# A change to a kernel

A Trainium2 kernel in raw Bass. Each change is traced through the code before it is run; then its result is given, and at the end why.

## The inputs

From the reference program:

~~~python
D_MODEL = 1024
BATCH = 1
SEQ = 512
DEPTH = 4
DEC_BATCH = 8
DEC_SEQ = 1
PAST_LEN = 256
PAGE_SIZE = 128
N_MIXERS = 3
N_A = (DEPTH + 2) // 3
N_B = (DEPTH + 1) // 3
N_C = DEPTH // 3
HG_HEADS = 8
HG_DK = 128
HG_DV = D_MODEL // HG_HEADS
HG_F = HG_HEADS * HG_DK
HG_CHUNK = 32
HG_IN = 2 * HG_F + 2 * D_MODEL
AT_HEADS = 8
AT_DH = D_MODEL // AT_HEADS
IDX_HEADS = 8
IDX_DIM = 64
TOPK_MAX = 256
Q_BLOCK = 128
REL_BUCKETS = 32
REL_MAX_DIST = 128
DSA_IN = 3 * AT_HEADS * AT_DH + IDX_HEADS * IDX_DIM + IDX_DIM + IDX_HEADS
NEG_BIG = -1e30
S5_GROUP = 16
S5_GROUPS = D_MODEL // S5_GROUP
S5_STATE = 64
S5_DT_MIN = 1e-3
S5_DT_MAX = 1e-1
FFN_HIDDEN = 4 * D_MODEL
DN_ALPHA = (2 * DEPTH) ** 0.25
DN_BETA = (8 * DEPTH) ** -0.25
LN_EPS = 1e-5
RMS_EPS = 1e-6
kernel_name = 'hgrn2_dsa_s5_hybrid_decode_step'
~~~

The reference program's inputs, by name, type and shape:

~~~text
x_prompt: float32 [1, 512, 1024]
x_sample: float32 [8, 1, 1024]
state_hgrn: float32 [2, 8, 8, 128, 128]
cache_k: float32 [1, 20, 128, 8, 128]
cache_v: float32 [1, 20, 128, 8, 128]
cache_kidx: float32 [1, 20, 128, 64]
page_table: int32 [8, 2]
state_s5_re: float32 [1, 8, 64, 64]
state_s5_im: float32 [1, 8, 64, 64]
hg_w_in: float32 [2, 1024, 4096]
hg_lb: float32 [4, 1024]
hg_gnorm: float32 [2, 1024]
hg_w_out: float32 [2, 1024, 1024]
dsa_w_in: float32 [1, 1024, 3656]
dsa_kln_g: float32 [1, 64]
dsa_kln_b: float32 [1, 64]
dsa_w_out: float32 [1, 1024, 1024]
rel_bias: float32 [32, 8]
s5_a_re: float32 [1, 64, 64]
s5_a_im: float32 [1, 64, 64]
s5_log_dt: float32 [1, 64]
s5_b_re: float32 [1, 64, 64, 16]
s5_b_im: float32 [1, 64, 64, 16]
s5_c_re: float32 [1, 64, 16, 64]
s5_c_im: float32 [1, 64, 16, 64]
s5_d: float32 [1, 1024]
s5_w_glu: float32 [1, 1024, 2048]
s5_b_glu: float32 [1, 2048]
ln_mix_g: float32 [4, 1024]
ln_mix_b: float32 [4, 1024]
mlp_w1: float32 [4, 1024, 4096]
mlp_w2: float32 [4, 4096, 1024]
ln_ffn_g: float32 [4, 1024]
ln_ffn_b: float32 [4, 1024]
~~~

## The kernel

This version passes the check below. Parts that the changes do not touch are left out, as marked.

~~~python
import math
from contextlib import ExitStack
import numpy as np
import concourse.bass as bass
from concourse import mybir
F32 = mybir.dt.float32
F32R = mybir.dt.float32r
I32 = mybir.dt.int32
U8 = mybir.dt.uint8
ALU = mybir.AluOpType
ACT = mybir.ActivationFunctionType
AX = mybir.AxisListType
P = 128
D = 1024
KT = D // P
NP_ = 512
NS = 8
N = NP_ + NS
NH2 = N // 2
TB = NP_ // P
# ... lines 21 to 24 left out
HEADS = 8
# ... lines 26 to 28 left out
DH = 128
IH = 8
IDX_DIM = 64
PAST = 256
SK = PAST + 1
HN = HEADS * NS
PSEL = 128
SSEL = SK // 4
REL = 32
ROW = 640
NPOOL = 20
NEG = -1e30
# ... lines 41 to 43 left out
SPL = 4
AHEAD = SPL - 1
# ... lines 46 to 58 left out
class Chain:
    def __init__(self, eng, sem):
        self.eng, self.sem, self.n, self.at = eng, sem, 0, None
    def mark(self, ins):
        ins.then_inc(self.sem, 1)
        self.n += 1
    def wait(self):
        self.eng.wait_ge(self.sem, self.n if self.at is None else self.at + self.n)
    def step(self, ins):
        self.mark(ins)
        self.wait()
# ... lines 70 to 76 left out
def trunk(nc, I, O, kinds=KINDS):
    ctx = ExitStack()
    def sb(name, shape, dt=F32, c=ctx):
        return c.enter_context(nc.sbuf_tensor(name, shape, dt))
    def sem(name):
        return ctx.enter_context(nc.semaphore(name))
# ... lines 83 to 89 left out
    lw = sb("lw", [P, 8, N])
    rsum, rsq, mean, rstd = lw[:, 0, :], lw[:, 1, :], lw[:, 4, :], lw[:, 5, :]
    ident = sb("ident", [P, P])
# ... lines 93 to 96 left out
    eps = sb("eps", [P, 2])
# ... lines 98 to 103 left out
    ones = sb("ones", [P, P], F32, c)
# ... lines 105 to 111 left out
    ctx.enter_context(nc.sbuf_tensor("dsa_consts", [P, 3, P], F32))
# ... lines 113 to 130 left out
    mixB = sb("mixB", [P, KT, N], F32, c)
    vtk = sb("vtk", [P, TB, HEADS, P], F32, c)
    qi = sb("qi", [P, 4, N], F32, c)
    sc = sb("sc", [P, TB, NP_], F32, c)
    pg = sb("pg", [P, 2, 2, D], F32, c)
    bsm = sb("bsm", [P, 12, SK + 3], F32, c)
    relb = sb("relb", [REL, HEADS + HN], F32, c)
    oh_p = sb("oh_p", [REL, ROW + SK], F32, c)
# ... lines 139 to 154 left out
    lwf, rf = (a[:].rearrange("p a n -> p (a n)") for a in (lw, r))
# ... lines 156 to 160 left out
    t0s = rf[:, 3 * D:3 * D + NP_].rearrange("p (t n) -> p t n", n=P)
    yg = rf[:, 3 * D + NP_:4 * D].rearrange("p (t b) -> p t b", b=NB)
    irep = ident[0:32, 0:32]
    di = s5v[0:32].rearrange("p a t -> p (a t)")[:, 8 * S5T:12 * S5T].rearrange("p (t c) -> p t c", c=32)
    braw = rf[:, 3 * D:4 * D].rearrange("p (a t c) -> p a t c", a=2, c=16)
# ... lines 166 to 175 stand in the diff
    ot = lw[:, 3, :]
    osq = lw[:, 4, :]
    orstd = lw[:, 5, :]
    sgg = lw[:, 6, :]
    eb = lw[:, 7, :]
    def both(l, m, changed):
        v = qk[:, l, :, :]
        step = list(v.ap)[0]
        off, hop = (m, NP_ - m) if changed else (0, NP_ + m)
# ... lines 185 to 190 left out
    lp = ctx.enter_context(nc.psum_tensor("lp", [P, 4, 512], F32))
    mb = ctx.enter_context(nc.psum_tensor("mb", [P, 4, 512], F32))
    raw_loaded = [sem(f"raw_loaded{i}") for i in range(RAW)]
    w_high, w_low, w_low_dve, chunk_done = sem("w_high"), sem("w_low"), sem("w_low_dve"), sem("chunk_done")
    tile_out = sem("tile_out")
# ... lines 196 to 198 left out
    norm_ready, x_ready, xh_ready, xl_ready = sem("norm_ready"), sem("x_ready"), sem("xh_ready"), sem("xl_ready")
# ... lines 200 to 203 left out
    stored = sem("stored")
    zeroed = sem("zeroed")
    mix_ready = sem("mix_ready")
    gates, gated, f_ready, lvl_ready, lvl_kept = sem("gates"), sem("gated"), sem("f_ready"), sem("lvl_ready"), sem("lvl_kept")
    tok_ready, tok_copied, att_ready, att_merged = sem("tok_ready"), sem("tok_copied"), sem("att_ready"), sem("att_merged")
    upd_ready, states_ready, vz_ready, su_ready = sem("upd_ready"), sem("states_ready"), sem("vz_ready"), sem("su_ready")
    sf_ready, snew_ready, o_ready, so_ready = sem("sf_ready"), sem("snew_ready"), sem("o_ready"), sem("so_ready")
    ot_ready, osq_ready, ms_ready, orstd_ready = sem("ot_ready"), sem("osq_ready"), sem("ms_ready"), sem("orstd_ready")
    s0_loaded, s0_stored = ([sem(f"s0_{a}{b}") for b in range(2)] for a in ("loaded", "stored"))
    st_stored = sem("st_stored")
    (ki_raw, ki_stats, ki_var, ki_rstd, ki_norm, ki_ready, wi_psum, wi_ready, w3_ready, dot_ready, relu_done, score_added,
     kx_own, sdot_ready, srelu_done, s8_ready, s8_out, top_done, sneg_ready, b_loaded, rows_ready, rows_out, rows_stored,
     vtr_ready, vtr_out, pages_used, spsum, slog, sy_ready, sprod, sz_ready, sz_out, sl_ready, sexp, sp_ready, spt_ready,
     spt_out, sbc_out, log_ready, l_ready, exp_done, p_ready, ptr_ready, ptr_out, pv_ready, pv_out) = (
        sem("b_" + n) for n in
        """ki_raw ki_stats ki_var ki_rstd ki_norm ki_ready wi_psum wi_ready w3_ready dot_ready relu_done score_added
# ... lines 220 to 230 stand in the diff
        sem("s5_" + n) for n in
        """loaded dt arg mag red sin zeroed xp_ready xs_stored xr_samples p_built q_built
     trs_ready pt_out bd_ready s_ready s_free k_ready kd_added t0_out h_built y_done yg_ready ys_stored
     ys_loaded glu_done n_ready stored""".split())
    xr_loaded = [sem("s5_xr_loaded0"), sem("s5_xr_loaded1")]
# ... lines 236 to 242 stand in the diff
    sl = bsm[0:HN, 6, 0:SK]
    w3 = bsm[0:4, 7, 0:2 * NS * NS].rearrange("k (a n m) -> k a n m", a=2, n=NS)
    wi8 = bsm[0:4, 8, 0:2 * NS]
    ltok = bsm[:, 9, 0:P]
    sprodt = bsm[:, 9, P:P + HN]
    sptt = bsm[:, 10, 0:P]
    sdiag = bsm[0:HN, 10, P:P + HN]
    sbc = bsm[:, 11, 0:HN]
    rep8 = bsm[0:NS, 7, P:P + HN]
    oh4 = bsm[0:4, 7, P + HN:P + 2 * HN]
    vs8 = bsm[:, 8, 16:80].rearrange("p (h n) -> p h n", h=HEADS)
    wtk = bsm[:, 8, 80:112].rearrange("p (b h) -> p b h", h=IH)
    top8 = bsm[:, 8, 112:120]
    wwi = bsm[:, 8, 128:192].rearrange("p (k h) -> p k h", h=IH)
# ... lines 257 to 268 stand in the diff
                         mix=mixes))
        mixes += 1 if kind == 1 else 8
        occ[kind] += 1
# ... lines 272 to 277 left out
        before = sum(min(max(n - a, 0), b - a) for a, b in by_dve)
# ... lines 279 to 290 left out
        for first, end in zip(cuts, cuts[1:]):
# ... lines 292 to 307 left out
    def _(pool):
        link = Chain(pool, pool_link)
# ... lines 310 to 335 left out
        pool.memset(ones[:], 1.0).then_inc(consts_set, 1)
# ... lines 337 to 343 left out
        for y in plan:
# ... lines 345 to 348 left out
            if y["kind"] == 1:
                regs = {}
                def page(slot_ap, src, k, done):
# ... lines 352 to 361 stand in the diff
                    for g in range(2):
                        page(pg[:, u % 2, g, :], I["kpages"] if u < NS else I["vpages"], 2 * (u % NS) + g,
                             pg_loaded[u % 2])
                pool.wait_ge(pt_loaded, 16)
# ... lines 366 to 383 stand in the diff
                pool.wait_ge(x_ready, 16 * y["i"])
                pool.wait_ge(chunk_done, y["c"])
                pool.memset(xr[:, :, 0:NS], 0.0).then_inc(s5_zeroed, 1)
                pool.memset(xr[:, :, NS + NB:XW], 0.0).then_inc(s5_zeroed, 1)
                pool.memset(rf[:, 0:3 * D], 0.0).then_inc(s5_zeroed, 1)
# ... lines 389 to 426 left out
    def _(act):
        link = Chain(act, act_link)
# ... lines 429 to 432 left out
        def high_at(n):
            if n >= CHUNKS:
                return
            act.wait_ge(raw_loaded[n % RAW], 16 * (n // RAW + 1))
            if n >= SPL:
                act.wait_ge(chunk_done, n - SPL + 1)
            act.activation(wh[:, n % SPL, :], raw[:, n % RAW, :], ACT.Copy).then_inc(w_high, 1)
# ... lines 440 to 451 left out
        def finish_norm(ln, y, last):
# ... lines 453 to 457 left out
            for m in range(KT):
                act.wait_ge(norm_ready, 8 * ln + m + 1)
                act.activation(x[:, m, :], lw[:, 6 + m % 2, :], ACT.Identity, scale=lnp[:, kind, y["i"], m:m + 1],
                               bias=lnp[:, kind + 1, y["i"], m:m + 1]).then_inc(x_ready, 1)
# ... lines 462 to 481 left out
        for y in plan:
            ln = 2 * y["i"]
            c0, t0 = y["c"], y["t"]
            if y["kind"] == 0:
# ... lines 486 to 518 left out
                for h in range(HEADS + 1):
# ... lines 520 to 533 left out
                    for n in range(NS):
                        ins = act.activation(s0b[:, G % 2, n, :], s0b[:, G % 2, n, :], ACT.Copy,
                                             scale=fq[:, 4 * p, NP_ + n:NP_ + n + 1])
# ... lines 537 to 584 left out
            if y["kind"] == 1:
# ... lines 586 to 588 left out
                def copy_tile(c, dst, **kw):
                    act.wait_ge(chunk_done, c0 + c + 1)
                    T = t0 + c
                    act.activation(halves(dst), lp[:, 2 * (T % 2):2 * (T % 2) + 2, 0:NH2], ACT.Copy, **kw
                                   ).then_inc(tile_out, 1)
                def scores(u):
                    qb, h = IUNITS[u]
                    w = (qb + 1) * P
                    act.wait_ge(dot_ready, u + 1)
                    if u >= 2:
                        act.wait_ge(score_added, u - 1)
                    act.activation(rl[:, u % 2, 0:w], mb[:, u % 4, 0:w], ACT.Relu, scale=IDX_DIM ** -0.5
                                   ).then_inc(relu_done, 1)
                act.preload_act_table_set("natural_log_exp_and_others")
                act.wait_ge(tile_out, t0)
                high_at(c0 + AHEAD)
                copy_tile(0, kiT)
                act.wait_ge(tile_out, t0 + 1)
                act.activation(rl[:, 0, :], kiT, ACT.Square).then_inc(ki_raw, 1)
                for c in range(1, 5):
                    high_at(c0 + c + AHEAD)
# ... lines 610 to 617 stand in the diff
                        act.wait_ge(ki_ready, 1)
                        act.dma_start(O["kidxT"], kiT[0:IDX_DIM, :]).then_inc(kv_stored, 16)
                act.wait_ge(wi_psum, 1)
                act.activation(wtk[:, 1:TB, :], mb[:, 0, 0:3 * IH].rearrange("p (b h) -> p b h", h=IH), ACT.Copy,
                               scale=IH ** -0.5).then_inc(wi_ready, 1)
                act.activation(wi8, mb[0:4, 1, 0:2 * NS], ACT.Copy, scale=IH ** -0.5).then_inc(wi_ready, 1)
                act.wait_ge(rows_ready, 1)
                act.activation(rowb[:, 0:512], mb[0:HEADS, 2, :], ACT.Copy).then_inc(rows_out, 1)
                act.activation(rowb[:, 512:ROW], mb[0:HEADS, 3, 0:ROW - 512], ACT.Copy).then_inc(rows_out, 1)
                act.wait_ge(rows_out, 2)
                act.dma_start(bias_rows, rowb.unsqueeze(1).to_broadcast([HEADS, P, ROW])).then_inc(rows_stored, 16)
                def load_bias(h):
                    if h >= 2:
# ... lines 631 to 659 stand in the diff
                            act.dma_start(O["kT"], kT[:]).then_inc(kv_stored, 16)
                    else:
                        h = c - 21
                        if h >= 2:
                            act.wait_ge(vtr_ready, h - 1)
                            act.wait_ge(v_stored[h % 2], 16 * (h // 2))
# ... lines 666 to 705 stand in the diff
                tail, ttail = c0 + 29, t0 + 29
            if y["kind"] == 2:
                act.wait_ge(x_ready, 16 * y["i"])
                act.wait_ge(chunk_done, c0)
                for dst, src in ((s5v[:, 0:3, :], "s5_ab"), (braw, "s5_b"), (cc_, "s5_c"), (s5s[:], "s5_s"),
                                 (s5d[:], "s5_d"), (s5g[:], "s5_g")):
                    act.dma_start(dst, I[src]).then_inc(s5_loaded, 16)
                for k in range(KT):
                    act.activation(xp[:, k], x[:, k, 0:NP_].rearrange("p (b j) -> p j b", j=BLK), ACT.Copy).then_inc(xp_ready, 1)
# ... lines 715 to 718 left out
                act.activation(s5v[:, 2, :], s5v[:, 2, :], ACT.Exp).then_inc(s5_dt, 1)
                act.wait_ge(s5_arg, 1)
                act.activation(s5v[:, 12, :], s5v[:, 3, :], ACT.Exp, scale=float(BLK)).then_inc(s5_mag, 1)
# ... lines 722 to 739 left out
                def turned_out(k):
                    for g in range(2):
                        act.wait_ge(trs_ready, 2 * k + g + 1)
                        if k and g == 0:
                            act.wait_ge(s_ready, k)
                        act.activation(ptr[:, 2 * g:2 * g + 2].rearrange("p t a s -> p (t a s)"), lp[:, 3, :], ACT.Copy
                                       ).then_inc(pt_out, 1)
                    if k:
                        act.wait_ge(k_ready, k)
                    act.activation(bd, pn[:, :, :, 0, :], ACT.Copy).then_inc(bd_ready, 1)
# ... lines 750 to 799 left out
                for m in range(KT):
                    for a in range(2):
                        T = t0 + 2 * m + a
# ... lines 803 to 824 left out
            for half in range(2):
# ... lines 826 to 828 left out
                def hidden(i):
                    for c in range(4):
                        n = c1 + c + AHEAD
                        high(i * 4 + n, n % SPL, n % RAW, i * (4 // RAW) + n // RAW)
                        T = t1 + c
# ... lines 834 to 861 left out
    def _(dve):
        link = Chain(dve, dve_link)
# ... lines 864 to 929 left out
        for y in plan:
            ln = 2 * y["i"]
            c0, t0 = y["c"], y["t"]
            if y["kind"] == 0:
# ... lines 934 to 1005 left out
                    dve.wait_ge(gated, 2 * (G + 1))
                    dve.tensor_tensor(mixA[:, h, :], g_, orstd, ALU.mult).then_inc(mix_ready, 1)
# ... lines 1008 to 1020 stand in the diff
                                      wi8[:, a * NS:(a + 1) * NS].unsqueeze(2).to_broadcast([4, NS, NS]), ALU.mult
                                      ).then_inc(w3_ready, 1)
                for u, (qb, h) in enumerate(IUNITS):
                    w = (qb + 1) * P
                    wcol = wtk[:, qb, (h % 2) * 4 + h // 2:(h % 2) * 4 + h // 2 + 1]
                    dve.wait_ge(relu_done, u + 1)
                    if h:
                        dve.wait_ge(score_added, u)
                        ins = dve.scalar_tensor_tensor(sc[:, qb, 0:w], rl[:, u % 2, 0:w], wcol, sc[:, qb, 0:w],
                                                       ALU.mult, ALU.add)
# ... lines 1031 to 1041 stand in the diff
                    rows = a.shape[0]
                    for _ in range(k // 8):
                        link.step(dve.max(top8[0:rows, :], a))
                        link.step(dve.match_replace(a, top8[0:rows, :], a, TAKEN))
                    return dve.tensor_scalar(a, a, TAKEN / 2, NEG, ALU.is_gt, ALU.mult)
                dve.wait_ge(s8_out, 1)
                select(s8, SSEL).then_inc(sneg_ready, 1)
                dve.tensor_copy(sc[:, 0, 0:P], cmask[:]).then_inc(top_done, 1)
                for qb in range(1, TB):
                    link.step(dve.tensor_tensor(sc[:, qb, qb * P:(qb + 1) * P], sc[:, qb, qb * P:(qb + 1) * P], cmask[:], ALU.add))
                    select(sc[:, qb, 0:(qb + 1) * P], PSEL).then_inc(top_done, 1)
                dve.wait_ge(rows_stored, 16)
# ... lines 1054 to 1097 stand in the diff
                ar, ai, dt, mag, nr, den, ta, tb_, zr, zi, mag4 = (s5v[:, a, :] for a in (0, 1, 2, 3, 4, 5, 6, 7, 8, 9, 12))
                abr, abi = (apow[:, a, :, 1] for a in range(2))
                def mul(out, a, b):
                    link.mark(dve.tensor_tensor(out, a, b, ALU.mult))
# ... lines 1102 to 1199 left out
                def turn(k, out, src, cs):
                    tab = rot[:, cs, 4 * k:4 * k + 4, :].unsqueeze(2).to_broadcast([P, 4, 2, NB])
                    return dve.tensor_tensor(out, tab, src, ALU.mult)
# ... lines 1203 to 1272 left out
    def _(pe):
# ... lines 1274 to 1276 left out
        def chunk(low, slot, T, hi, lo, k0, start, stop, split=None, ks=range(KT)):
            if 0 in ks:
                pe.wait_ge(*low)
            for k in ks:
# ... lines 1281 to 1283 left out
                for half in range(2):
                    t = slice(half * NH2, (half + 1) * NH2)
                    first, last = start and k == 0, stop and k == KT - 1
# ... lines 1287 to 1290 left out
        def tile(n, T, split=None):
            if T >= 2:
                pe.wait_ge(tile_out, T - 1)
            chunk(low_count(n), n % SPL, T, xh, xl, 0, True, True, split).then_inc(chunk_done, 1)
        def part(n, T, ks, split=None):
            if 0 in ks and T >= 2:
                pe.wait_ge(tile_out, T - 1)
            ins = chunk(low_count(n), n % SPL, T, xh, xl, 0, True, True, split, ks)
            if KT - 1 in ks:
                ins.then_inc(chunk_done, 1)
# ... lines 1301 to 1375 left out
        def dsa(y, c0, t0):
# ... lines 1377 to 1387 left out
            pe.wait_ge(x_ready, 16 * y["i"])
# ... lines 1389 to 1392 left out
            for a in range(2):
                for k in range(KT):
                    ins = pe.matmul(mb[0:4, 1, a * NS:(a + 1) * NS], wwi[:, k, 4 * a:4 * a + 4], x[:, k, NP_:N],
                                    start=k == 0, stop=k == KT - 1)
            ins.then_inc(wi_psum, 1)
# ... lines 1398 to 1408 stand in the diff
                    pe.wait_ge(wi_ready, 2)
                else:
# ... lines 1411 to 1517 stand in the diff
            ln = 2 * y["i"]
            c0, t0 = y["c"], y["t"]
# ... lines 1520 to 1613 left out
            for half in range(2):
# ... lines 1615 to 1626 left out
                with pe.Fori(lo_, hi_) as i:
                    for c in range(4):
                        T = t1 + c
# ... lines 1630 to 1634 left out
                with pe.Fori(0, KT // 2) as i:
                    for m in range(2):
                        T = t2 + m
# ... lines 1638 to 1652 left out
def layouts(i):
# ... lines 1654 to 1683 left out
        for half in range(2):
# ... lines 1685 to 1711 left out
    out["rep8"] = np.tile(np.eye(NS, dtype=np.float32), (1, HEADS))
# ... lines 1713 to 1733 left out
OUTS = dict(yT=(P, KT, N), hg_p=(2, HEADS, P, P), hg_s=(2, NS, HEADS, P, P), kidxT=(IDX_DIM, N), kT=(P, KT, N),
            vT=(P, KT, N), s5_p=(P, 2, S5T), s5_s=(P, 2, S5T, NS))
def kernel(**inputs):
# ... lines 1737 to 1740 left out
    I = {n[3:]: nc.dram_tensor(n, a.shape, mybir.dt.from_np(a.dtype), kind="ExternalInput").ap() for n, a in arrays.items()}
# ... lines 1742 to 1753 left out
~~~

## The check

Each version is built for the chip and then run in the instruction-level simulator with its race detector on. The run must end, and the outputs must be finite and agree with the reference within bounds. A version can fail by a data race, a semaphore race, a deadlock, NaN or inf, wrong values, a read of memory that it has not written, or a refusal by the build. The simulator fills memory that was never written with NaN and refuses most reads of bytes that still belong to an earlier tile. The race detector takes semaphore waits and drains, with what follows from them, as order. Queue order serves between TensorE's matmuls and transposes, except in the row-tile case below; on another engine it does not order a compute instruction's write after an earlier compute instruction's read, whatever the distance. It also counts as data races, when nothing orders them, two engines on one PSUM bank and 32-partition quadrant, reads included; two matmuls from different row tiles of one tiling mode into one bank and quadrant; and two Pool instructions in which different Q7 cores both read or both write the same 16 partitions, the cores being counted from each operand's start partition. A wait on an engine's compute instruction covers its earlier compute instructions. Most reads of SBUF or PSUM bytes last written under another tensor's name are refused, padding included.

## Change 1, to the kernel above

~~~diff
--- before.py
+++ after.py
@@ -166,10 +166,8 @@
     kT = r
     vT = lw[:, 0:2, :]
     kiT = lw[:, 2, :]
-    tb = lw[:, 0:2, 0:NP_]
+    tb = qi[:, 0:2, 0:NP_]
     rl = lw[:, 3:5, :]
-    pb_ = lw[:, 3:5, :]
-    pt_ = lw[:, 5:7, :]
     fq = r
     gt = lw[:, 0:2, :]
     sgq = lw[:, 2, :]
@@ -220,11 +218,11 @@
      kx_own sdot_ready srelu_done s8_ready s8_out top_done sneg_ready loaded rows_ready rows_out rows_stored
      vtr_ready vtr_out pages_used spsum slog sy_ready sprod sz_ready sz_out sl_ready sexp sp_ready spt_ready
      spt_out sbc_out log_ready l_ready exp_done p_ready ptr_ready ptr_out pv_ready pv_out""".split())
-    kx_loaded = [sem("b_kx_loaded0"), sem("b_kx_loaded1")]
+    kx_loaded = sem("b_kx_loaded")
     pg_loaded = [sem("b_pg_loaded0"), sem("b_pg_loaded1")]
     tb_loaded = [sem("b_tb_loaded0"), sem("b_tb_loaded1")]
     v_stored = [sem("b_v_stored0"), sem("b_v_stored1")]
-    pt_loaded, kv_stored = sem("b_pt_loaded"), sem("b_kv_stored")
+    pt_loaded, kv_stored, vs_ready = sem("b_pt_loaded"), sem("b_kv_stored"), sem("b_vs_ready")
     (s5_loaded, s5_dt, s5_arg, s5_mag, s5_red, s5_sin, s5_zeroed, xp_ready, xs_stored, xr_samples, p_built, q_built,
      trs_ready, pt_out, bd_ready, s_ready, s_free, k_ready, kd_added, t0_out, h_built, y_done, yg_ready, ys_stored,
      ys_loaded, glu_done, s5n_ready, s5_stored) = (
@@ -236,7 +234,7 @@
     xs = nc.dram_tensor("s5_xs", (KT, 4, 32, BLK, NB), F32, kind="Internal").ap()
     ys = nc.dram_tensor("s5_ys", (KT, 4, BLK, 32, NB), F32, kind="Internal").ap()
     bias_rows = nc.dram_tensor("bias_rows", (HEADS, P, ROW), F32, kind="Internal").ap()
-    kx = bsm[:, 0:2, 0:SK]
+    kx = rf[:, 0:NS * SK].rearrange("p (n s) -> p n s", s=SK)
     srl = bsm[0:4, 2:4, 0:SK]
     s8 = bsm[0:NS, 4, 0:SK]
     zb = bsm[0:HN, 5, 0:SK]
@@ -257,12 +255,19 @@
     s_small = bsm[:, 11, HN:HN + 8]
     a_small = bsm[:, 11, HN + 8:HN + 24]
     rowb = bsm[0:HEADS, 9:12, :].rearrange("p a b -> p (a b)")[:, 0:ROW]
+    def pb(u, w):
+        return (lw[:, 3, 0:w], lw[:, 4, 0:w], qi[:, 2, 0:w])[u % 3]
+    def pt(u, w):
+        return (lw[:, 5, 0:w], lw[:, 6, 0:w], lw[:, 7, 0:w], qi[:, 3, 0:w])[u % 4]
+    pagev = mb[:, 1, 256:256 + HN]
     def nmx(u):
         return a_small[:, 4 + u % 2:5 + u % 2]
     def sme(u):
         return a_small[:, 8 + u % 2:9 + u % 2]
     UNITS = [(h, qb) for h in range(HEADS) for qb in range(TB)]
     IUNITS = [(qb, h) for qb in range(1, TB) for h in range(IH)]
+    NU = len(UNITS)
+    TURN, VALUE = 2, 6
     plan, cn, tn, occ, mixes = [], 0, 0, [0, 0, 0], 0
     for i, kind in enumerate(kinds):
         plan.append(dict(kind=kind, c=cn, t=tn, cm=cn + MIX_CHUNKS[kind], tm=tn + MIX_CHUNKS[kind], i=i, j=occ[kind],
@@ -352,10 +357,8 @@
                     pid = pool.value_load(pts[0:1, k:k + 1], min_val=0, max_val=NPOOL - 1)
                     pool.dma_start(slot_ap, src[bass.ds(pid, 1), :, :].rearrange("o p w -> (o p) w")).then_inc(done, 16)
                 def index_pages(n):
-                    if n >= 2:
-                        pool.wait_ge(sdot_ready, n - 1)
                     for g in range(2):
-                        page(kx[:, n % 2, g * P:(g + 1) * P], I["kidxT"], 2 * n + g, kx_loaded[n % 2])
+                        page(kx[:, n, g * P:(g + 1) * P], I["kidxT"], 2 * n + g, kx_loaded)
                 def kv_pages(u):
                     if u >= 2:
                         pool.wait_ge(pages_used, u - 1)
@@ -366,18 +369,17 @@
                 low_at(y["c"] + AHEAD)
                 kv_pages(0)
                 kv_pages(1)
+                pool.wait_ge(x_ready, 16 * y["i"])
                 for c in range(1, 29):
-                    if c == 1:
-                        index_pages(0)
-                        index_pages(1)
                     low_at(y["c"] + c + AHEAD)
-                    if c == 6:
-                        for n in range(2, NS):
-                            index_pages(n)
-                    if c >= 16 and c % 2 == 0:
-                        kv_pages(c // 2 - 6)
-                for u in range(NS + 1, 2 * NS):
-                    kv_pages(u)
+                    if c <= 4:
+                        index_pages(2 * c - 2)
+                        index_pages(2 * c - 1)
+                    if 14 <= c <= 21:
+                        kv_pages(c - 12)
+                    if c >= 24:
+                        kv_pages(c - 14)
+                kv_pages(2 * NS - 1)
                 split(mixB, 8 * (3 * y["i"] + 1))
                 tail = y["c"] + 29
             if y["kind"] == 2:
@@ -610,8 +612,8 @@
                     copy_tile(c, qi[:, c - 1, :])
                     if c == 1:
                         act.wait_ge(ki_var, 1)
-                        link.step(act.activation(pt_[:, 0, :], pt_[:, 0, :], ACT.Ln, bias=eps[:, 0:1]))
-                        act.activation(pt_[:, 0, :], pt_[:, 0, :], ACT.Exp, scale=-0.5).then_inc(ki_rstd, 1)
+                        link.step(act.activation(lw[:, 5, :], lw[:, 5, :], ACT.Ln, bias=eps[:, 0:1]))
+                        act.activation(lw[:, 5, :], lw[:, 5, :], ACT.Exp, scale=-0.5).then_inc(ki_rstd, 1)
                         act.wait_ge(ki_norm, 1)
                         act.wait_ge(b_loaded, 16 * 8)
                         act.activation(kiT, kiT, ACT.Identity, scale=kiln[:, 0:1], bias=kiln[:, 1:2]).then_inc(ki_ready, 1)
@@ -631,29 +633,74 @@
                         act.wait_ge(l_ready, TB * (h - 1))
                     elif h == 0:
                         act.wait_ge(rows_stored, 16)
-                        for s in v_stored:
-                            act.wait_ge(s, 16 * HEADS // 2)
+                        act.wait_ge(sdot_ready, NS)
+                        act.wait_ge(dot_ready, len(IUNITS))
                     flat = bias_rows[h, :, :].rearrange("p i -> (p i)")
                     act.dma_start(tb[:, h % 2, :], flat[P - 1:P - 1 + P * (ROW - 1)].rearrange("(p i) -> p i", i=ROW - 1)[:, 0:NP_]
                                   ).then_inc(tb_loaded[h % 2], 16)
-                order = list(range(5, 29))
-                for c in order[:2]:
-                    high_at(c0 + c + AHEAD)
-                    copy_tile(c, mixB[:, c - 5, :])
-                for u in range(len(IUNITS)):
-                    scores(u)
-                for n in range(NS):
+                def sample_scores(n):
                     act.wait_ge(sdot_ready, n + 1)
                     if n:
                         act.wait_ge(s8_ready, n)
                     act.activation(srl, mb[0:4, 0:2, 0:SK], ACT.Relu, scale=IDX_DIM ** -0.5).then_inc(srelu_done, 1)
-                act.wait_ge(s8_ready, NS)
-                act.activation(s8, mb[0:NS, 2, 0:SK], ACT.Copy).then_inc(s8_out, 1)
-                for c in order[2:]:
+                def turned_out(u):
+                    w = (UNITS[u][1] + 1) * P
+                    act.wait_ge(ptr_ready, u + 1)
+                    if u >= 4:
+                        act.wait_ge(pv_ready, u - 3)
+                    act.activation(pt(u, w), mb[:, 2, 0:w], ACT.Copy).then_inc(ptr_out, 1)
+                def slot(s):
+                    it, i = s // 4, s % 4
+                    if i == 1 and 1 <= it <= HEADS:
+                        act.wait_ge(vtr_ready, it)
+                        act.activation(vtk[:, :, it - 1, :], mb[:, 2, :].rearrange("p (b d) -> p b d", d=P), ACT.Copy
+                                       ).then_inc(vtr_out, 1)
+                    if s >= VALUE and (s - VALUE) % TB == TB - 1:
+                        h = (s - VALUE) // TB
+                        act.wait_ge(pv_ready, s - VALUE + 1)
+                        act.activation(mixB[:, h, 0:NP_], mb[:, 3, :], ACT.Copy).then_inc(pv_out, 1)
+                    if TURN <= s < NU + TURN:
+                        turned_out(s - TURN)
+                    if s < NU:
+                        h, qb = UNITS[s]
+                        w = (qb + 1) * P
+                        act.wait_ge(l_ready, s + 1)
+                        act.activation(pb(s, w), pb(s, w), ACT.Exp, bias=nmx(s), accum_out=sme(s)).then_inc(exp_done, 1)
+                        if qb == TB - 1 and h + 2 < HEADS:
+                            load_bias(h + 2)
+                for c in range(5, 29):
                     high_at(c0 + c + AHEAD)
+                    if 6 <= c < 9:
+                        for u in range(8 * (c - 6), 8 * (c - 5)):
+                            scores(u)
+                    if 9 <= c < 13:
+                        sample_scores(2 * (c - 9))
+                        sample_scores(2 * (c - 9) + 1)
+                    if c == 13:
+                        act.wait_ge(s8_ready, NS)
+                        act.activation(s8, mb[0:NS, 2, 0:SK], ACT.Copy).then_inc(s8_out, 1)
+                        load_bias(0)
+                        load_bias(1)
+                    if c == 21:
+                        act.wait_ge(pages_used, NS)
+                        act.activation(ltok, mb[:, 3, 0:P], ACT.Copy).then_inc(slog, 1)
+                        act.wait_ge(sz_ready, 1)
+                        act.activation(zb, mb[0:HN, 1, 0:SK], ACT.Copy).then_inc(sz_out, 1)
+                    if c == 23:
+                        act.wait_ge(spt_ready, 1)
+                        act.activation(sptt, mb[:, 1, 0:P], ACT.Copy).then_inc(spt_out, 1)
+                        act.activation(sbc, mb[:, 1, P:P + HN], ACT.Copy).then_inc(sbc_out, 1)
+                    if c >= 21:
+                        for i in range(4):
+                            slot(4 * (c - 21) + i)
+                            if c == 22 and i == 1:
+                                act.wait_ge(sl_ready, 1)
+                                act.activation(sl, sl, ACT.Exp, bias=a_small[0:HN, 1:2], accum_out=a_small[0:HN, 2:3]).then_inc(sexp, 1)
                     if c < 13:
                         copy_tile(c, mixB[:, c - 5, :])
                     elif c < 21:
+                        if c == 13:
+                            act.wait_ge(sdot_ready, NS)
                         copy_tile(c, kT[:, c - 13, :])
                         if c == 20:
                             act.wait_ge(tile_out, t0 + 21)
@@ -666,40 +713,11 @@
                         copy_tile(c, vT[:, h % 2, :])
                         act.wait_ge(tile_out, t0 + c + 1)
                         act.dma_start(O["vT"][:, h, :], vT[:, h % 2, :]).then_inc(v_stored[h % 2], 16)
-                        link.mark(act.activation(vs8[:, h, :], vT[:, h % 2, NP_:N], ACT.Copy))
-                        act.wait_ge(vtr_ready, h + 1)
-                        act.activation(vtk[:, :, h, :], mb[:, h % 2, :].rearrange("p (b d) -> p b d", d=P), ACT.Copy
-                                       ).then_inc(vtr_out, 1)
-                load_bias(0)
-                load_bias(1)
-                act.wait_ge(spsum, 1)
-                act.activation(ltok, mb[:, 3, 0:P], ACT.Copy).then_inc(slog, 1)
-                act.wait_ge(sz_ready, 1)
-                act.activation(zb, mb[0:HN, 2, 0:SK], ACT.Copy).then_inc(sz_out, 1)
-                act.wait_ge(sl_ready, 1)
-                act.activation(sl, sl, ACT.Exp, bias=a_small[0:HN, 1:2], accum_out=a_small[0:HN, 2:3]).then_inc(sexp, 1)
-                act.wait_ge(spt_ready, 1)
-                act.activation(sptt, mb[:, 3, 0:P], ACT.Copy).then_inc(spt_out, 1)
-                act.activation(sbc, mb[:, 1, 0:HN], ACT.Copy).then_inc(sbc_out, 1)
-                for u in range(len(UNITS) + 1):
-                    if u < len(UNITS):
-                        h, qb = UNITS[u]
-                        w = (qb + 1) * P
-                        act.wait_ge(l_ready, u + 1)
-                        act.activation(pb_[:, u % 2, 0:w], pb_[:, u % 2, 0:w], ACT.Exp, bias=nmx(u), accum_out=sme(u)
-                                       ).then_inc(exp_done, 1)
-                    if u:
-                        h, qb = UNITS[u - 1]
-                        w = (qb + 1) * P
-                        act.wait_ge(ptr_ready, u)
-                        if u >= 3:
-                            act.wait_ge(pv_ready, u - 2)
-                        act.activation(pt_[:, (u - 1) % 2, 0:w], mb[:, 2 + (u - 1) % 2, 0:w], ACT.Copy).then_inc(ptr_out, 1)
-                        if qb == TB - 1:
-                            act.wait_ge(pv_ready, u)
-                            act.activation(mixB[:, h, 0:NP_], lp[:, h % 2, :], ACT.Copy).then_inc(pv_out, 1)
-                            if h + 2 < HEADS:
-                                load_bias(h + 2)
+                        act.activation(vs8[:, h, :], vT[:, h % 2, NP_:N], ACT.Copy).then_inc(vs_ready, 1)
+                for s in range(NU, NU + VALUE):
+                    slot(s)
+                for s in v_stored:
+                    act.wait_ge(s, 16 * HEADS // 2)
                 act.wait_ge(pv_out, HEADS)
                 act.wait_ge(mix_ready, y["mix"] + 1)
                 split(mixB, 8 * (3 * y["i"] + 1), None, 0)
@@ -1008,13 +1026,15 @@
                 tail, ttail = c0 + 32, t0 + 32
             if y["kind"] == 1:
                 dve.wait_ge(ki_stats, 1)
-                km, kv_, t_ = pt_[:, 1, :], pt_[:, 0, :], rl[:, 1, :]
+                km, kv_, t_ = lw[:, 6, :], lw[:, 5, :], rl[:, 1, :]
                 link.step(dve.tensor_copy(halves(km), mb[:, 0:2, 0:NH2]))
                 link.step(dve.tensor_tensor(t_, km, km, ALU.mult))
                 dve.tensor_tensor(halves(kv_), mb[:, 2:4, 0:NH2], halves(t_), ALU.subtract).then_inc(ki_var, 1)
                 link.step(dve.tensor_tensor(kiT, kiT, km, ALU.subtract))
                 dve.wait_ge(ki_rstd, 1)
                 dve.tensor_tensor(kiT, kiT, kv_, ALU.mult).then_inc(ki_norm, 1)
+                dve.wait_ge(ki_ready, 1)
+                dve.tensor_copy(kx[:, :, PAST], kiT[:, NP_:N]).then_inc(kx_own, 1)
                 dve.wait_ge(wi_ready, 2)
                 for a in range(2):
                     dve.tensor_tensor(w3[:, a, :, :], oh4.rearrange("k (n m) -> k n m", n=NS),
@@ -1031,11 +1051,6 @@
                     else:
                         ins = dve.tensor_scalar(sc[:, qb, 0:w], rl[:, u % 2, 0:w], wcol, None, ALU.mult)
                     ins.then_inc(score_added, 1)
-                for n in range(NS):
-                    if n >= 2:
-                        dve.wait_ge(sdot_ready, n - 1)
-                    dve.wait_ge(ki_ready, 1)
-                    dve.tensor_copy(kx[:, n % 2, PAST:SK], kiT[:, NP_ + n:NP_ + n + 1]).then_inc(kx_own, 1)
                 dve.wait_ge(score_added, len(IUNITS))
                 dve.wait_ge(b_loaded, 16 * 8)
                 def select(a, k):
@@ -1054,44 +1069,49 @@
                 dve.wait_ge(tile_out, t0 + 21)
                 dve.tensor_tensor(sprodt.rearrange("p (h n) -> p h n", h=HEADS), mixB[:, :, NP_:N], kT[:, :, NP_:N], ALU.mult
                                   ).then_inc(sprod, 1)
-                dve.wait_ge(sy_ready, 1)
-                dve.wait_ge(sz_out, 1)
-                link.step(dve.scalar_tensor_tensor(sl, mb[0:HN, 1, 0:SK], DH ** -0.5, zb, ALU.mult, ALU.add))
-                link.step(dve.reduce_max(s_small[0:HN, 0:1], sl, AX.X))
-                dve.tensor_scalar(a_small[0:HN, 1:2], s_small[0:HN, 0:1], -1.0, None, ALU.mult).then_inc(sl_ready, 1)
-                dve.wait_ge(sexp, 1)
-                link.step(dve.reciprocal(s_small[0:HN, 1:2], a_small[0:HN, 2:3]))
-                link.step(dve.tensor_scalar(sl, sl, s_small[0:HN, 1:2], None, ALU.mult))
-                dve.tensor_scalar(sdiag, ident[0:HN, 0:HN], sl[:, PAST:SK], None, ALU.mult).then_inc(sp_ready, 1)
+                def sample_logits():
+                    dve.wait_ge(sy_ready, 1)
+                    dve.wait_ge(sz_out, 1)
+                    link.step(dve.scalar_tensor_tensor(sl, mb[0:HN, 1, 0:SK], DH ** -0.5, zb, ALU.mult, ALU.add))
+                    link.step(dve.reduce_max(s_small[0:HN, 0:1], sl, AX.X))
+                    dve.tensor_scalar(a_small[0:HN, 1:2], s_small[0:HN, 0:1], -1.0, None, ALU.mult).then_inc(sl_ready, 1)
+                def sample_probs():
+                    dve.wait_ge(sexp, 1)
+                    link.step(dve.reciprocal(s_small[0:HN, 1:2], a_small[0:HN, 2:3]))
+                    link.step(dve.tensor_scalar(sl, sl, s_small[0:HN, 1:2], None, ALU.mult))
+                    dve.tensor_scalar(sdiag, ident[0:HN, 0:HN], sl[:, PAST:SK], None, ALU.mult).then_inc(sp_ready, 1)
                 dve.wait_ge(top_done, TB)
-                for u in range(len(UNITS) + 1):
-                    if u < len(UNITS):
-                        h, qb = UNITS[u]
+                for s in range(NU + 1):
+                    if s == 4:
+                        sample_logits()
+                    if s == 6:
+                        sample_probs()
+                    if s < NU:
+                        h, qb = UNITS[s]
                         w = (qb + 1) * P
-                        pw = pb_[:, u % 2, 0:w]
-                        dve.wait_ge(log_ready, u + 1)
-                        if u >= 2:
-                            dve.wait_ge(ptr_ready, u - 1)
+                        dve.wait_ge(log_ready, s + 1)
+                        if s >= 3:
+                            dve.wait_ge(ptr_ready, s - 2)
                         if qb == 0:
                             dve.wait_ge(tb_loaded[h % 2], 16 * (h // 2 + 1))
                         off = P * (TB - 1 - qb)
-                        link.step(dve.scalar_tensor_tensor(pw, mb[:, u % 2, 0:w], DH ** -0.5, tb[:, h % 2, off:off + w],
+                        link.step(dve.scalar_tensor_tensor(pb(s, w), mb[:, 0, 0:w], DH ** -0.5, tb[:, h % 2, off:off + w],
                                                            ALU.mult, ALU.add))
-                        link.step(dve.tensor_tensor_reduce(out=pw, in0=pw, in1=sc[:, qb, 0:w], scale=1.0, scalar=3 * NEG,
+                        link.step(dve.tensor_tensor_reduce(out=pb(s, w), in0=pb(s, w), in1=sc[:, qb, 0:w], scale=1.0, scalar=3 * NEG,
                                                            op0=ALU.add, op1=ALU.max, accum_out=s_small[:, 2:3]))
-                        dve.tensor_scalar(nmx(u), s_small[:, 2:3], -1.0, None, ALU.mult).then_inc(l_ready, 1)
-                    if u:
-                        h, qb = UNITS[u - 1]
+                        dve.tensor_scalar(nmx(s), s_small[:, 2:3], -1.0, None, ALU.mult).then_inc(l_ready, 1)
+                    if s:
+                        h, qb = UNITS[s - 1]
                         w = (qb + 1) * P
-                        pw = pb_[:, (u - 1) % 2, 0:w]
-                        dve.wait_ge(exp_done, u)
-                        dve.wait_ge(p_ready, u - 1)
-                        link.step(dve.reciprocal(s_small[:, 3:4], sme(u - 1)))
-                        dve.tensor_scalar(pw, pw, s_small[:, 3:4], None, ALU.mult).then_inc(p_ready, 1)
+                        dve.wait_ge(exp_done, s)
+                        dve.wait_ge(p_ready, s - 1)
+                        link.step(dve.reciprocal(s_small[:, 3:4], sme(s - 1)))
+                        dve.tensor_scalar(pb(s - 1, w), pb(s - 1, w), s_small[:, 3:4], None, ALU.mult).then_inc(p_ready, 1)
                 dve.wait_ge(pages_used, 2 * NS)
                 dve.wait_ge(sbc_out, 1)
+                dve.wait_ge(vs_ready, HEADS)
                 link.step(dve.tensor_tensor(vs8, vs8, sbc.rearrange("p (h n) -> p h n", h=HEADS), ALU.mult))
-                dve.tensor_tensor(mixB[:, :, NP_:N], lp[:, 2, 0:HN].rearrange("p (h n) -> p h n", h=HEADS),
+                dve.tensor_tensor(mixB[:, :, NP_:N], pagev.rearrange("p (h n) -> p h n", h=HEADS),
                                   vs8, ALU.add).then_inc(mix_ready, 1)
                 tail, ttail = c0 + 29, t0 + 29
             if y["kind"] == 2:
@@ -1398,11 +1418,8 @@
             pe.matmul(mb[0:HEADS, 2, :], relb[:, 0:8], oh_p[:, 0:512], start=True, stop=True)
             pe.matmul(mb[0:HEADS, 3, 0:ROW - 512], relb[:, 0:8], oh_p[:, 512:ROW], start=True, stop=True
                       ).then_inc(rows_ready, 1)
-            tile(c0 + 5, t0 + 5)
-            tile(c0 + 6, t0 + 6)
-            pe.wait_ge(ki_ready, 1)
-            pe.wait_ge(rows_out, 2)
-            for u, (qb, h) in enumerate(IUNITS):
+            def index_dots(u):
+                qb, h = IUNITS[u]
                 w = (qb + 1) * P
                 half = slice(64 * (h % 2), 64 * (h % 2) + 64)
                 if u < 4:
@@ -1411,107 +1428,137 @@
                     pe.wait_ge(relu_done, u - 3)
                 pe.matmul(mb[:, u % 4, 0:w], qi[half, h // 2, qb * P:(qb + 1) * P], kiT[half, 0:w], start=True, stop=True
                           ).then_inc(dot_ready, 1)
-            pe.wait_ge(relu_done, len(IUNITS))
-            pe.wait_ge(w3_ready, 2)
-            for n in range(NS):
-                pe.wait_ge(kx_loaded[n % 2], 32 * (n // 2 + 1))
-                pe.wait_ge(kx_own, n + 1)
+            def sample_dots(n):
                 if n:
                     pe.wait_ge(srelu_done, n)
                 for a in range(2):
                     half = slice(64 * a, 64 * a + 64)
-                    ins = pe.matmul(mb[0:4, a, 0:SK], qi[half, :, NP_ + n], kx[half, n % 2, :], start=True, stop=True)
+                    ins = pe.matmul(mb[0:4, a, 0:SK], qi[half, :, NP_ + n], kx[half, n, :], start=True, stop=True)
                 ins.then_inc(sdot_ready, 1)
+            def sample_sums(n):
                 pe.wait_ge(srelu_done, n + 1)
                 for a in range(2):
                     ins = pe.matmul(mb[0:NS, 2, 0:SK], w3[:, a, n, :], srl[:, a, :], start=n == 0 and a == 0,
                                     stop=n == NS - 1 and a == 1)
                 ins.then_inc(s8_ready, 1)
-            for c in range(7, 29):
-                tile(c0 + c, t0 + c)
-                if c >= 14 and c % 2 == 0:
-                    n = (c - 14) // 2
-                    pe.wait_ge(pg_loaded[n % 2], 32 * (n // 2 + 1))
-                    pe.wait_ge(tile_out, t0 + 13)
+            def page_logits(n):
+                pe.wait_ge(pg_loaded[n % 2], 32 * (n // 2 + 1))
+                pe.wait_ge(tile_out, t0 + 13)
+                for g in range(2):
+                    for h in range(HEADS):
+                        col = g * HN + h * NS + n
+                        ins = pe.matmul(mb[:, 3, col:col + 1], pg[:, n % 2, g, h * P:(h + 1) * P],
+                                        mixB[:, h, NP_ + n:NP_ + n + 1], start=True, stop=True)
+                ins.then_inc(pages_used, 1)
+            def page_values(n):
+                slot_ = (NS + n) % 2
+                pe.wait_ge(pg_loaded[slot_], 32 * ((NS + n) // 2 + 1))
+                for h in range(HEADS):
+                    col = h * NS + n
                     for g in range(2):
-                        for h in range(HEADS):
-                            col = g * HN + h * NS + n
-                            ins = pe.matmul(mb[:, 3, col:col + 1], pg[:, n % 2, g, h * P:(h + 1) * P],
-                                            mixB[:, h, NP_ + n:NP_ + n + 1], start=True, stop=True)
-                    ins.then_inc(pages_used, 1)
-                if c >= 22:
-                    turn_values(c - 22, t0)
-            turn_values(HEADS - 1, t0)
-            pe.wait_ge(vtr_out, HEADS)
-            pe.wait_ge(tile_out, t0 + 29)
-            pe.wait_ge(sprod, 1)
-            pe.matmul(mb[0:HN, 1, PAST:SK], sprodt, ones[:, 0:1], start=True, stop=True).then_inc(spsum, 1)
-            pe.wait_ge(slog, 1)
-            for g in range(2):
-                ins = pe.transpose(mb[0:HN, 1, g * P:(g + 1) * P], ltok[:, g * HN:(g + 1) * HN], ident[:])
-            ins.then_inc(sy_ready, 1)
-            pe.wait_ge(sneg_ready, 1)
-            pe.matmul(mb[0:HN, 2, 0:SK], relb[:, 8:72], oh_p[:, ROW:ROW + SK], start=True, stop=False)
-            pe.matmul(mb[0:HN, 2, 0:SK], rep8, s8, start=False, stop=True).then_inc(sz_ready, 1)
-            pe.wait_ge(sp_ready, 1)
-            for g in range(2):
-                pe.transpose(mb[:, 3, g * HN:(g + 1) * HN], sl[:, g * P:(g + 1) * P], ident[0:HN, 0:HN])
-            pe.matmul(mb[:, 1, 0:HN], ones[0:HN, :], sdiag, start=True, stop=True).then_inc(spt_ready, 1)
-            pe.wait_ge(spt_out, 1)
+                        ins = pe.matmul(pagev[:, col:col + 1], pg[:, slot_, g, h * P:(h + 1) * P],
+                                        sptt[:, g * HN + col:g * HN + col + 1], start=g == 0, stop=g == 1)
+                ins.then_inc(pages_used, 1)
             def logits(u):
                 h, qb = UNITS[u]
                 w = (qb + 1) * P
-                if u >= 2:
-                    pe.wait_ge(l_ready, u - 1)
-                pe.matmul(mb[:, u % 2, 0:w], mixB[:, h, qb * P:(qb + 1) * P], kT[:, h, 0:w], start=True, stop=True
+                if u == 0:
+                    pe.wait_ge(tile_out, t0 + 21)
+                    pe.wait_ge(s8_out, 1)
+                if u:
+                    pe.wait_ge(l_ready, u)
+                pe.matmul(mb[:, 0, 0:w], mixB[:, h, qb * P:(qb + 1) * P], kT[:, h, 0:w], start=True, stop=True
                           ).then_inc(log_ready, 1)
             def turn(u):
                 h, qb = UNITS[u]
                 pe.wait_ge(p_ready, u + 1)
-                if u >= 2:
-                    pe.wait_ge(ptr_out, u - 1)
+                if u:
+                    pe.wait_ge(ptr_out, u)
+                it = (u + TURN) // 4 if (u + TURN) % 4 else (u + TURN) // 4 - 1
+                if 1 <= it:
+                    pe.wait_ge(vtr_out, min(it, HEADS))
                 for s in range(qb + 1):
-                    ins = pe.transpose(mb[:, 2 + u % 2, s * P:(s + 1) * P], pb_[:, u % 2, s * P:(s + 1) * P], ident[:])
+                    ins = pe.transpose(mb[:, 2, s * P:(s + 1) * P], pb(u, NP_)[:, s * P:(s + 1) * P], ident[:])
                 ins.then_inc(ptr_ready, 1)
+            def turn_values(h, turned):
+                pe.wait_ge(tile_out, t0 + 21 + h + 1)
+                pe.wait_ge(ptr_out, turned)
+                for b in range(TB):
+                    ins = pe.transpose(mb[:, 2, b * P:(b + 1) * P], vT[:, h % 2, b * P:(b + 1) * P], ident[:])
+                ins.then_inc(vtr_ready, 1)
             def values(u):
                 h, qb = UNITS[u]
                 pe.wait_ge(ptr_out, u + 1)
-                if qb == 0 and h >= 2:
-                    pe.wait_ge(pv_out, h - 1)
+                pe.wait_ge(vtr_out, h + 1)
+                if u == 0:
+                    pe.wait_ge(slog, 1)
+                if qb == 0 and h:
+                    pe.wait_ge(pv_out, h)
                 for s in range(qb + 1):
-                    ins = pe.matmul(lp[:, h % 2, qb * P:(qb + 1) * P], vtk[:, s, h, :], pt_[:, u % 2, s * P:(s + 1) * P],
+                    ins = pe.matmul(mb[:, 3, qb * P:(qb + 1) * P], vtk[:, s, h, :], pt(u, NP_)[:, s * P:(s + 1) * P],
                                     start=s == 0, stop=s == qb)
                 ins.then_inc(pv_ready, 1)
-            def page_values(n):
-                slot = (NS + n) % 2
-                pe.wait_ge(pg_loaded[slot], 32 * ((NS + n) // 2 + 1))
-                for h in range(HEADS):
-                    col = h * NS + n
+            def slot(s):
+                it, i = s // 4, s % 4
+                if i == 1 and 1 <= it <= HEADS:
+                    turn_values(it - 1, min(s - TURN, NU))
+                if VALUE <= s:
+                    values(s - VALUE)
+                if s < NU:
+                    logits(s)
+                if TURN <= s < NU + TURN:
+                    turn(s - TURN)
+            tile(c0 + 5, t0 + 5)
+            pe.wait_ge(ki_ready, 1)
+            pe.wait_ge(rows_out, 2)
+            for c in range(6, 9):
+                for i in range(4):
+                    part(c0 + c, t0 + c, (2 * i, 2 * i + 1))
+                    index_dots(8 * (c - 6) + 2 * i)
+                    index_dots(8 * (c - 6) + 2 * i + 1)
+            pe.wait_ge(relu_done, len(IUNITS))
+            pe.wait_ge(w3_ready, 2)
+            pe.wait_ge(kx_loaded, 32 * NS)
+            pe.wait_ge(kx_own, 1)
+            for c in range(9, 13):
+                for i in range(4):
+                    n = 2 * (c - 9) + i // 2
+                    part(c0 + c, t0 + c, (2 * i, 2 * i + 1))
+                    (sample_dots, sample_sums)[i % 2](n)
+            for c in range(13, 21):
+                tile(c0 + c, t0 + c)
+                page_logits(c - 13)
+            for it in range(HEADS):
+                c = 21 + it
+                if it == 0:
+                    pe.wait_ge(sneg_ready, 1)
+                    pe.wait_ge(s8_out, 1)
+                    pe.matmul(mb[0:HN, 1, 0:SK], relb[:, 8:72], oh_p[:, ROW:ROW + SK], start=True, stop=False)
+                    pe.matmul(mb[0:HN, 1, 0:SK], rep8, s8, start=False, stop=True).then_inc(sz_ready, 1)
+                if it == 1:
+                    pe.wait_ge(sz_out, 1)
+                    pe.wait_ge(sprod, 1)
+                    pe.matmul(mb[0:HN, 1, PAST:SK], sprodt, ones[:, 0:1], start=True, stop=True)
+                    pe.wait_ge(slog, 1)
                     for g in range(2):
-                        ins = pe.matmul(lp[:, 2, col:col + 1], pg[:, slot, g, h * P:(h + 1) * P],
-                                        sptt[:, g * HN + col:g * HN + col + 1], start=g == 0, stop=g == 1)
-                ins.then_inc(pages_used, 1)
-            pe.wait_ge(sbc_out, 1)
-            logits(0)
-            logits(1)
-            for u in range(len(UNITS)):
-                if u + 2 < len(UNITS):
-                    logits(u + 2)
-                turn(u)
-                if u:
-                    values(u - 1)
-                if u % TB == TB - 1:
-                    page_values(u // TB)
-            values(len(UNITS) - 1)
-        def turn_values(h, t0):
-            pe.wait_ge(tile_out, t0 + 21 + h + 1)
-            if h >= 2:
-                pe.wait_ge(vtr_out, h - 1)
-            elif h == 0:
-                pe.wait_ge(s8_out, 1)
-            for b in range(TB):
-                ins = pe.transpose(mb[:, h % 2, b * P:(b + 1) * P], vT[:, h % 2, b * P:(b + 1) * P], ident[:])
-            ins.then_inc(vtr_ready, 1)
+                        ins = pe.transpose(mb[0:HN, 1, g * P:(g + 1) * P], ltok[:, g * HN:(g + 1) * HN], ident[:])
+                    ins.then_inc(sy_ready, 1)
+                if it == 2:
+                    pe.wait_ge(sp_ready, 1)
+                    for g in range(2):
+                        pe.transpose(mb[:, 1, g * HN:(g + 1) * HN], sl[:, g * P:(g + 1) * P], ident[0:HN, 0:HN])
+                    pe.matmul(mb[:, 1, P:P + HN], ones[0:HN, :], sdiag, start=True, stop=True).then_inc(spt_ready, 1)
+                if it >= 3:
+                    pe.wait_ge(spt_out, 1)
+                    pe.wait_ge(sbc_out, 1)
+                    page_values(it - 3)
+                for i in range(4):
+                    part(c0 + c, t0 + c, (2 * i, 2 * i + 1))
+                    slot(4 * it + i)
+            for s in range(NU, NU + VALUE):
+                slot(s)
+                if s < NU + 3:
+                    page_values(s - NU + 5)
         pe.wait_ge(consts_set, 7)
         pe.wait_ge(const_loaded, 64)
         for y in plan:
~~~

### Trace

1. Hunks in order.
- `tb` moves to `qi[:, 0:2]`; `pb_`, `pt_` go.
- `kx_loaded` becomes one semaphore; `vs_ready` is new.
- `kx` moves into `r` (8 × 257 columns).
- `pb` has 3 slots (lw3, lw4, qi2), `pt` 4 (lw5–7, qi3); `pagev` is `mb` bank 1, columns 256–319; NU=32, TURN=2, VALUE=6.
- Pool: `index_pages` loses its wait; `kv_pages` is rescheduled; an `x_ready` wait is added.
- ScalarE: renames; new `load_bias` waits; scores and slots run inside the chunk loop.
- VectorE: one `kx` copy; the sample softmax runs at s=4 and s=6; logits come from bank 0.
- TensorE: bank 0 logits, 1 samples, 2 transposes, 3 values, interleaved with `part`.

2. `kx` in `r`. It spans 2056 columns, rows 0–3 of `kT`. Pool's 16 DMAs fill columns 0–255 of each sample; VectorE fills column 256 after `ki_ready`. TensorE waits `kx_loaded, 32 * NS` = 256, the full count. The Trainium skill, "DMA: Bandwidth & Descriptors", warns that partial counts on a shared semaphore can pass early; no partial count is waited on. Can the `kT` copy overwrite it early? `act.wait_ge(sdot_ready, NS)` at c=13 precedes all copies. The earlier users of `r` are left out; the printed guard is `pool.wait_ge(x_ready, 16 * y["i"])`.

3. `qi` reuse. `load_bias(0)` waits `sdot_ready` 8 and `dot_ready` 24, the last readers of `qi`; `load_bias(1)` is issued behind those waits. `load_bias(2)` in slot 3 needs `l_ready` 4, after head 0's last read of `tb`. The first write of qi2 follows `log_ready` 3, which covers the earlier TensorE reads; qi3 follows `ptr_ready` 4.

4. `pb` and `pt` rotation. `pb(3)` = lw3 waits `ptr_ready` 1, the transpose of unit 0; `pb(31)` waits 29, unit 28. `pt(4)` waits `pv_ready` 1; `pt(31)` waits 28, unit 27. The first writes of lw3/lw4 follow VectorE's `score_added` 24 wait. lw5/lw6 were last read before `ki_norm`. `nmx(s)` is rewritten after `exp_done` s−1, and `sme(s)` after `l_ready` s+1, which follows the stepped reciprocal of s−2.

5. Bank 0. `logits(0)` follows `srelu_done` 8, waited in `sample_sums(7)`. `logits(u)` waits `l_ready` u, after VectorE's read of u−1.

6. Bank 1, in sequence. The Trainium skill, "PSUM — Partial Sum Buffer", counts any two engines on one bank and quadrant as a collision, whatever the columns. The chain is: `sz` matmuls, `sz_ready`, ScalarE `zb`, `sz_out`, it=1 writes, `sy_ready`, VectorE read, `sp_ready`, it=2 writes, `spt_ready`, two ScalarE reads, `spt_out`/`sbc_out`, `page_values`, `pages_used` 16, VectorE read. Every link is a printed wait. `page_values` runs n=0–4 at it=3–7 and n=5–7 at s=32–34. Each column's two matmuls are adjacent, so a later `start` clears bits only of finished columns.

7. Bank 2. `sample_sums` accumulates over n while other matmuls use `lp` and banks 0–1 only. `turn(0)` follows the `s8_out` wait in `logits(0)`. Slot 5: three turns are issued, `turn_values(0, 3)` waits `ptr_out` 3; `turn(3)` has it=1 and waits `vtr_out` 1. Slot 8: `turn(6)` has it=1, and no new value transpose intervenes. Slot 33: 31 turns issued, `turned`=31; `turn(31)` waits `vtr_out` 8. The counts match.

8. Bank 3. `page_logits(0)` follows `relu_done` 24. `ltok` waits `pages_used` 8. `values(0)` waits `slog`; `values(4)` waits `pv_out` 1. ScalarE copies at s=9 (`pv_ready` 4) through s=37 (`pv_ready` 32), overwriting `mixB[:, h, 0:NP_]` after head h's logits, which that wait covers.

9. Row tiles. In `index_dots` u%2 = h%2, so each bank sees one half; `sample_dots` pairs bank a with half a. In `index_dots` and `sample_dots` no bank mixes row tiles.

10. `vT` rewrite. `vs8` reads slot h%2 on ScalarE, and head h+2 overwrites it. Is that ordered? `act.wait_ge(tile_out, t0 + c + 1)` for head h+1 waits on a later ScalarE instruction and covers the read. `vtr_ready` h−1 and `v_stored` cover the other readers. VectorE reads `vs8` after `vs_ready` 8.

11. Deadlock, chunks 6–13. ScalarE enters c after `chunk_done` c0+c. `index_dots(4)` needs `relu_done` 1 from ScalarE's c=6, which needs only chunk 5. `part(c)` needs the copy of tile c−2, made at the end of ScalarE's c−2. At c=9, dots, Relu and sums alternate for n=0,1, with chunk 8 done. At c=13 `s8_ready` 8 arrives with chunk 12's last step.

12. Deadlock, Pool. c=14 issues u=2 after `pages_used` 1 (after tile 13); `page_logits(2)` needs it at c=15. c=21 issues u=9 after 8. c=24 issues u=10 after 9, `page_values(0)` at it=3; it is needed at it=5. c=28 issues u=14 after 13, then u=15 after 14 (s=32, which needs u=13). Each page pair is issued after the wait on the previous count of its `pg_loaded`. `low_at` is left out.

13. Deadlock, slots. VectorE at s=4 needs `sy_ready`; TensorE's slot 3 needs only `l_ready` 3, `p_ready` 2 and `ptr_out` 1, all earlier. `turn_values(0)` needs `tile_out` t0+22, given at the end of ScalarE's c=21. In slot 5 ScalarE gets `vtr_ready` 1, releases `turn(3)` (`p_ready` 4 from iteration 4), then takes `l_ready` 6 and `sl_ready`, and gives `sexp` for s=6. At c=23 `spt_ready` needs `sp_ready` and TensorE's slot 7 (`p_ready` 6, `ptr_out` 5), none dependent on c=23. In slot 9 `pv_ready` 4 comes from `values(3)`, issued before `turn(7)`. In the tail, `turn_values(7)` needs t0+29, copied at c=28, and `p_ready` 32 comes in iteration 32.

14. Removed waits. `spsum` loses both its increment and its wait. The `v_stored` waits move to the end. `tile_out` t0+29 guarded `lp`, which attention no longer uses. `ltok`, `sptt` and `sbc` overlay `rowb` and follow `rows_stored` in `load_bias(0)`. No tensor is added.

15. No printed access is left unordered and no wait cycle appears. The riskiest new access is the early DMA into `r`, guarded by the `x_ready` wait and later by `sdot_ready`; next is bank 2's sharing, closed by `ptr_out` and `vtr_out`. The version should pass.

Verdict before the run: it passes the check (chance of passing: 80 in 100).

### Result

The version passed the check. It also gave the right result on a Trainium2 chip.

## Why change 1 passed

A near version failed with a data race:

~~~text
PsumBankConflict: PSUM bank conflict (core 0): Activation READ(lp) and the earlier PE WRITE(lp) both use PSUM bank 3, partitions 0-31, and nothing orders them: the earlier instruction is PE instruction #6312 and engine Activation is only synchronized with PE instructions through #6302.
Prior Instruction I-14974 :  PE Matmult out=[dt.float32@lp_set+1868:[[2048, 128], [1, 1]]] in=[dt.float32@mixB_set+1032:[[4160, 128], [1, 1]], dt.float32@pg_set+1152:[[4096, 128], [1, 128]]] start_tensor_calc=True stop_tensor_calc=True tile_size=(128, 128) tile_position=(0, 0) 
[cut]
~~~

From that version to this one (the hunks that bear on the fault; 10 others are left out):

~~~diff
--- before.py
+++ after.py
@@ -260,6 +260,5 @@
     def pt(u, w):
         return (lw[:, 5, 0:w], lw[:, 6, 0:w], lw[:, 7, 0:w], qi[:, 3, 0:w])[u % 4]
-    def side(b, rows, w):
-        return lp[0:rows, b, NH2:NH2 + w]
+    pagev = mb[:, 1, 256:256 + HN]
     def nmx(u):
         return a_small[:, 4 + u % 2:5 + u % 2]
@@ -684,19 +682,17 @@
                         load_bias(0)
                         load_bias(1)
-                    if c == 22:
-                        act.wait_ge(spsum, 1)
-                        act.activation(ltok, side(3, P, P), ACT.Copy).then_inc(slog, 1)
+                    if c == 21:
+                        act.wait_ge(pages_used, NS)
+                        act.activation(ltok, mb[:, 3, 0:P], ACT.Copy).then_inc(slog, 1)
+                        act.wait_ge(sz_ready, 1)
+                        act.activation(zb, mb[0:HN, 1, 0:SK], ACT.Copy).then_inc(sz_out, 1)
                     if c == 23:
-                        act.wait_ge(sz_ready, 1)
-                        act.activation(zb[:, 0:P], side(2, HN, P), ACT.Copy).then_inc(sz_out, 1)
-                        act.activation(zb[:, P:SK], side(3, HN, SK - P), ACT.Copy).then_inc(sz_out, 1)
-                    if c == 24:
                         act.wait_ge(spt_ready, 1)
-                        act.activation(sptt, side(0, P, P), ACT.Copy).then_inc(spt_out, 1)
-                        act.activation(sbc, side(1, P, HN), ACT.Copy).then_inc(sbc_out, 1)
+                        act.activation(sptt, mb[:, 1, 0:P], ACT.Copy).then_inc(spt_out, 1)
+                        act.activation(sbc, mb[:, 1, P:P + HN], ACT.Copy).then_inc(sbc_out, 1)
                     if c >= 21:
                         for i in range(4):
                             slot(4 * (c - 21) + i)
-                            if c == 23 and i == 1:
+                            if c == 22 and i == 1:
                                 act.wait_ge(sl_ready, 1)
                                 act.activation(sl, sl, ACT.Exp, bias=a_small[0:HN, 1:2], accum_out=a_small[0:HN, 2:3]).then_inc(sexp, 1)
@@ -1453,5 +1448,5 @@
                     for h in range(HEADS):
                         col = g * HN + h * NS + n
-                        ins = pe.matmul(side(3, P, P)[:, col:col + 1], pg[:, n % 2, g, h * P:(h + 1) * P],
+                        ins = pe.matmul(mb[:, 3, col:col + 1], pg[:, n % 2, g, h * P:(h + 1) * P],
                                         mixB[:, h, NP_ + n:NP_ + n + 1], start=True, stop=True)
                 ins.then_inc(pages_used, 1)
@@ -1496,4 +1491,6 @@
                 pe.wait_ge(ptr_out, u + 1)
                 pe.wait_ge(vtr_out, h + 1)
+                if u == 0:
+                    pe.wait_ge(slog, 1)
                 if qb == 0 and h:
                     pe.wait_ge(pv_out, h)
~~~

The weak point is PSUM for the sample path, now interleaved with projection chunks. The Trainium skill, "PSUM — Partial Sum Buffer", counts two engines on one bank and quadrant as a collision even at disjoint columns; the message enforces the same rule.

The near version used spare columns, `lp[0:rows, b, NH2:NH2 + w]`. The offset 1868 is 3 × 512 + 260 + 72: `side(3, P, P)`, column 72, so g=1, h=1, n=0. `mixB` +1032 and `pg` +1152 agree. This is the tenth matmul of `page_logits(0)`, matching #6312 − #6302. The reader is likely `copy_tile` of tile 13, which waits only on `chunk_done`. `pe.wait_ge(tile_out, t0 + 13)` covers copies only through tile 12.

That wait also stands in the passing versions; the bank protects them. `page_logits` writes `mb[:, 3, col:col + 1]`, which `copy_tile` does not read. ScalarE's last earlier read of that bank, `scores(23)`, is closed by `pe.wait_ge(relu_done, len(IUNITS))`. The `ltok` copy waits `act.wait_ge(pages_used, NS)`, and `values(0)` reuses the bank after `pe.wait_ge(slog, 1)`. The sources of `zb`, `sptt` and `sbc` likewise move from `lp` to `mb` bank 1, where the new `pagev` also lies.

The trace in hindsight. Step 8 decided it, with `relu_done` 24, `pages_used` 8 and `slog` around bank 3; steps 6 and 14 added the bank 1 chain and attention leaving `lp`. Step 15 ranked the DMA into `r` first, while the near version broke on PSUM bank sharing. Step 2 rested on left-out users of `r`, step 12 on `low_at`, and step 7 on the unprinted target of the matmuls in `chunk`. The simulator run settles those doubts for the check: no race and no deadlock there.

To carry over. When side matmuls are interleaved with a double-buffered projection, list for each PSUM bank every engine that touches it and find the wait between each pair. Free columns in a bank that another engine is evacuating are not free.
